# A change to a kernel

A Trainium2 kernel in Tile. Each change is traced through the code before it is run; then its result is given, and at the end why.

## The inputs

From the reference program:

~~~python
D_MODEL = 1024
BATCH = 1
SEQ = 256
DEPTH = 2
HEAD_DIM = 64
GLA_HEADS = 4
GLA_DK = 64
GLA_DV = 128
GLA_GATE_RANK = 16
GLA_GATE_NORM = 16.0
GLA_CHUNK = 64
MOBA_HEADS = 4
MOBA_BLOCK = 256
MOBA_TOPK = 3
MOBA_Q_CHUNK = 16
DSA_HEADS = 4
DSA_TOPK = 256
IDX_HEADS = 8
IDX_DIM = 64
DSA_Q_CHUNK = 64
ROPE_THETA = 500000.0
ROPE_FRACTION = 4
MIX_WIDTH = GLA_HEADS * GLA_DV + MOBA_HEADS * HEAD_DIM + DSA_HEADS * HEAD_DIM
N_EXPERTS = 16
N_GROUPS = 4
EXPERTS_PER_GROUP = N_EXPERTS // N_GROUPS
TOP_K = 2
D_FF = 512
DN_ALPHA = (2 * DEPTH) ** 0.25
DN_BETA = (8 * DEPTH) ** -0.25
LN_EPS = 1e-5
RMS_EPS = 1e-6
IN_WIDTHS = (
    GLA_HEADS * GLA_DK, GLA_HEADS * GLA_DK, GLA_HEADS * GLA_DV, GLA_GATE_RANK, GLA_HEADS * GLA_DV,
    MOBA_HEADS * HEAD_DIM, MOBA_HEADS * HEAD_DIM, MOBA_HEADS * HEAD_DIM,
    DSA_HEADS * HEAD_DIM, DSA_HEADS * HEAD_DIM, DSA_HEADS * HEAD_DIM,
    IDX_HEADS * IDX_DIM, IDX_DIM, IDX_HEADS,
)
IN_WIDTH = sum(IN_WIDTHS)
def setup_inputs(seed: int = 0) -> dict:
    key = jax.random.key(seed)
    ks = jax.random.split(key, 16)
    f32 = jnp.float32
    def normal(k, shape, scale):
        return jax.random.normal(k, shape, f32) * scale
    x = normal(ks[0], (BATCH, SEQ, D_MODEL), 1.0)
    offsets = jax.random.randint(ks[1], (BATCH, 1), 0, 4096, dtype=jnp.int32)
    positions = offsets + jnp.arange(SEQ, dtype=jnp.int32)[None, :]
    w_in = normal(ks[2], (DEPTH, D_MODEL, IN_WIDTH), D_MODEL ** -0.5)
    gla_gate_up = normal(ks[3], (DEPTH, GLA_GATE_RANK, GLA_HEADS * GLA_DK), GLA_GATE_RANK ** -0.5)
    gla_gate_bias = normal(ks[4], (DEPTH, GLA_HEADS * GLA_DK), 0.1)
    gla_norm_gain = 1.0 + normal(ks[5], (DEPTH, GLA_DV), 0.01)
    w_out = normal(ks[6], (DEPTH, MIX_WIDTH, D_MODEL), MIX_WIDTH ** -0.5 * DN_BETA)
    ln_mix_g = 1.0 + normal(ks[7], (DEPTH, D_MODEL), 0.01)
    ln_mix_b = normal(ks[8], (DEPTH, D_MODEL), 0.01)
    router_w = normal(ks[9], (D_MODEL, N_EXPERTS), D_MODEL ** -0.5)
    router_bias = normal(ks[10], (N_EXPERTS,), 0.01)
    w_expert_gate = normal(ks[11], (DEPTH, N_EXPERTS, D_MODEL, D_FF), D_MODEL ** -0.5)
    w_expert_up = normal(ks[12], (DEPTH, N_EXPERTS, D_MODEL, D_FF), D_MODEL ** -0.5)
    w_expert_down = normal(ks[13], (DEPTH, N_EXPERTS, D_FF, D_MODEL), D_FF ** -0.5 * DN_BETA)
    ln_ffn_g = 1.0 + normal(ks[14], (DEPTH, D_MODEL), 0.01)
    ln_ffn_b = normal(ks[15], (DEPTH, D_MODEL), 0.01)
    return {'x': x, 'positions': positions, 'w_in': w_in, 'gla_gate_up': gla_gate_up,
            'gla_gate_bias': gla_gate_bias, 'gla_norm_gain': gla_norm_gain, 'w_out': w_out,
            'ln_mix_g': ln_mix_g, 'ln_mix_b': ln_mix_b, 'router_w': router_w,
            'router_bias': router_bias, 'w_expert_gate': w_expert_gate,
            'w_expert_up': w_expert_up, 'w_expert_down': w_expert_down,
            'ln_ffn_g': ln_ffn_g, 'ln_ffn_b': ln_ffn_b}
def setup_inputs(seed=0):
    import zlib
    import numpy as np
    out = dict(_drawn_inputs(seed))
    spreads = {}
    factors = {'gla_norm_gain': 16.294}
    for name, (base, spread) in spreads.items():
        noise = np.random.default_rng([zlib.crc32(name.encode()), seed]).standard_normal(out[name].shape)
        drawn = base * np.exp(spread * noise) if base else spread * noise
        out[name] = __import__('jax').numpy.asarray(drawn.astype(out[name].dtype))
    for name, factor in factors.items():
        out[name] = (out[name] * factor).astype(out[name].dtype)
    return out
~~~

## The kernel

This version passes the check below. Parts that the changes do not touch are left out, as marked.

~~~python
import math
from contextlib import ExitStack
import concourse.bass as bass
import concourse.tile as tile
from concourse import mybir
from concourse._compat import with_exitstack
F32 = mybir.dt.float32
F32R = mybir.dt.float32r
BF = mybir.dt.bfloat16
I32 = mybir.dt.int32
AF = mybir.ActivationFunctionType
OP = mybir.AluOpType
AX = mybir.AxisListType
P = 128
D = 1024
KT = D // P
L = 256
NT = L // P
DEPTH = 2
IN_W = 3672
E = 16
FF = 512
CAP = 64
ALPHA = (2 * DEPTH) ** 0.25
LN_EPS = 1e-5
RMS_EPS = 1e-6
BIG = 1e30
SENT = -3e38
THETA = 500000.0
TWO_PI = 2.0 * math.pi
CHUNKS = {"I": ([(3088, 584)], (3, 3, 2), (292, 292)), "GV": ([(512, 528)], (3, 3, 2), (264, 264)),
          "GK": ([(0, 512)], (4, 4), (512,)), "S": ([(2320, 512)], (4, 4), (512,)),
          "V": ([(2064, 256), (2832, 256)], (4, 4), (512,)), "M": ([(1552, 512)], (4, 4), (512,)),
          "GG": ([(1040, 512)], (4, 4), (512,))}
ORDER = ("I", "M", "V", "GV", "S", "GK", "GG")
OUT_ORDER = (6, 4, 0, 2)
NFEED = 15
N_T1 = 6
N_T2 = 18
N_T4 = 8
N_SM = 12
N_WS = 3
N_LAST = 2
N_WARM = 8
N_WARM2 = 6
N_DVE = 768
N_P0 = 256
class Order:
    HOP = 100.0
    FAR = 170.0
    NEAR = {"PE": 0.0, "ACT": 0.0, "DVE": 125.0, "POOL": 100.0}
    SETS = {AF.Exp: 0, AF.Ln: 1, AF.Sigmoid: 2, AF.Silu: 3, AF.Sin: 4}
    def __init__(self, nc):
        self.nc = nc
        self.clk = {"PE": 0.0, "ACT": 0.0, "DVE": 0.0, "POOL": 0.0}
        self.ready = {}
        self.banks = [0.0] * 8
        self.held = {}
        self.tasks = []
        self.table = None
        self.pe = _Lane(self, nc.tensor, "PE")
        self.act = _Lane(self, nc.scalar, "ACT")
        self.dve = _Lane(self, nc.vector, "DVE")
        self.pool = _Lane(self, nc.gpsimd, "POOL")
    def when(self, aps):
        return max([self.ready[a.tensor.name][0] for a in aps if a.tensor.name in self.ready], default=0.0) + self.HOP
    def note(self, lane, cost, ins, outs):
# ... lines 68 to 79 left out
    def mark(self, name, lane):
        self.ready[name] = (self.clk[lane], lane)
    def take(self, name):
        self.banks.remove(min(self.banks))
        self.held[name] = 0.0
    def free(self, *aps):
        for a in aps:
            self.banks.append(self.held.pop(a.tensor.name))
    def due(self, want):
        if want is None:
            return 0.0
        if isinstance(want, int):
# ... lines 92 to 97 left out
        if callable(want):
            return 0.0 if want() else None
        if isinstance(want, list):
            return self.when(want)
        return self.when([want])
    def spawn(self, gen):
        t = [gen, None]
        if self._step(t):
            self.tasks.append(t)
    def _step(self, t):
        try:
            t[1] = next(t[0])
            return True
        except StopIteration:
            return False
    def poll(self):
        moved = True
        while moved:
            moved = False
            for t in list(self.tasks):
                d = self.due(t[1])
                if d is not None and d <= self.clk["PE"]:
                    if not self._step(t):
                        self.tasks.remove(t)
                    moved = True
                    break
    def run(self, backbone=None):
        b = [backbone, None]
        alive = backbone is not None
        while alive or (backbone is None and self.tasks):
            self.poll()
            if alive:
                d = self.due(b[1])
                if d is not None and d <= self.clk["PE"]:
                    alive = self._step(b)
                    continue
            dues = [self.due(t[1]) for t in self.tasks + ([b] if alive else [])]
            dues = [d for d in dues if d is not None]
            if not self.tasks and not alive:
                break
            assert dues, "nothing can go on"
            self.clk["PE"] = max(self.clk["PE"], min(dues))
class _Lane:
    def __init__(self, order, eng, lane):
        self.o, self.e, self.lane = order, eng, lane
    def cost(self, name, out, ins, kw):
        def free(a):
            n = 1
            for s in a.shape[1:]:
                n *= s
            return n
# ... lines 149 to 169 left out
        def call(*a, **kw):
            aps = [x for x in list(a) + list(kw.values()) if isinstance(x, bass.AP)]
            out = kw.get("out", a[0] if a else None)
            ins = [x for x in aps if x is not out and x is not kw.get("accum_out")]
            outs = [out] + ([kw["accum_out"]] if "accum_out" in kw else [])
            cost = self.cost(name, out, ins, kw)
            if name == "activation" and a[2] in self.o.SETS and self.o.SETS[a[2]] != self.o.table:
                self.o.table = self.o.SETS[a[2]]
                cost += 1283.0
            self.o.note(self.lane, cost, ins, outs)
            return fn(*a, **kw)
        return call
@with_exitstack
def trunk_kernel(ctx, tc, x, positions, w_in, gate_up, gate_bias, norm_gain, w_out, ln_mix_g, ln_mix_b,
                 router_w, router_bias, w_eg, w_eu, w_ed, ln_ffn_g, ln_ffn_b, out, manual=True, dbg=None):
    nc = tc.nc
    cp = ctx.enter_context(tc.tile_pool(name="cp", bufs=1))
    fp = ctx.enter_context(tc.tile_pool(name="fp", bufs=NFEED))
    wp = ctx.enter_context(tc.tile_pool(name="wp", bufs=1))
    pp = ctx.enter_context(tc.tile_pool(name="pp", bufs=8, space=bass.MemoryType.PSUM))
    ctx.enter_context(tc.manual_schedule())
    od = Order(nc)
    pe, act, dve, pool = od.pe, od.act, od.dve, od.pool
    def dram(a, off, *dims):
        return bass.AP(tensor=a.tensor, offset=a.offset + off, ap=[list(d) for d in dims])
    def bank(name="ps"):
        b = pp.tile([P, 512], F32, name=name, tag="ps")
        od.take(b.tensor.name)
        return b
    def t2(name, shape=(P, 512), dt=F32):
        return wp.tile(list(shape), dt, name=name, tag="t2", bufs=N_T2)
    def t4(name, shape, dt=F32):
        return wp.tile(list(shape), dt, name=name, tag="t4", bufs=N_T4)
    def t1(name, shape, dt=F32):
        return wp.tile(list(shape), dt, name=name, tag="t1", bufs=N_T1)
    def sm(name, n, dt=F32, parts=P):
        return wp.tile([parts, n], dt, name=name, tag="sm", bufs=N_SM)
    def hT4(name, dt):
        return t4(name, (P, 4, L), dt)
    specs = []
    def w_cols(arr, layer, rows, width, r0, nk, cols):
        o = 0
        res = []
        for c, n in cols:
            res.append(((slice(0, nk), slice(o, o + n)), dram(arr, layer * rows * width + r0 * P * width + c,
                                                              [width, P], [P * width, nk], [1, n])))
            o += n
        return res, nk, o
    def w_pair(arr, l, p, rows, width, r0, nk):
        res = []
        for i in range(2):
            res.append(((slice(i * nk, i * nk + nk), slice(0, width)),
                        dram(arr, (l * E + 2 * p + i) * rows * width + r0 * P * width,
                             [width, P], [P * width, nk], [1, width])))
        return res, 2 * nk, width
    for l in range(DEPTH):
        for key in ORDER:
            cols, groups, _ = CHUNKS[key]
            k0 = 0
            for i, nk in enumerate(groups):
                specs.append(((l, key, i), w_cols(w_in, l, D, IN_W, k0, nk, cols)))
                k0 += nk
        for k0 in OUT_ORDER:
            specs.append(((l, "O", k0), w_cols(w_out, l, D, D, k0, 2, [(0, D)])))
        for p in range(E // 2):
            for nm, arr in (("g", w_eg), ("u", w_eu)):
                for i in range(4):
                    specs.append(((l, nm, p, i), w_pair(arr, l, p, D, FF, 2 * i, 2)))
            for k in range(4):
                specs.append(((l, "d", p, k), w_pair(w_ed, l, p, FF, D, k, 1)))
    feed = {}
    issued = [0]
    extra = {(l, nm, 1, i) for l in range(DEPTH) for nm, i in (("g", 1), ("g", 3), ("u", 1), ("u", 3))}
    def more_extra(l):
        for key, (parts, nk, w) in specs:
            if key in extra and key[0] == l:
                ts = [t2("wx") for _ in range(nk)]
                for (ks, cs), src in parts:
                    for i in range(ks.start, ks.stop):
                        nc.sync.dma_start(ts[i], src[:, i - ks.start])
                feed[key] = ts
    def more(n=1):
        for _ in range(n):
            while issued[0] < len(specs) and specs[issued[0]][0] in extra:
                issued[0] += 1
            if issued[0] >= len(specs):
                return
            key, (parts, nk, w) = specs[issued[0]]
            issued[0] += 1
            t = fp.tile([P, nk, w], F32, name="wf", tag="wf")
            for (ks, cs), src in parts:
                nc.sync.dma_start(t[:, ks, cs], src)
            feed[key] = t
    def tap(name, ap):
        if dbg is not None and name in dbg:
            nc.sync.dma_start(dbg[name], ap)
    h = []
    for t in range(NT):
        z = t4("h", (P, D))
        for n in range(2):
            nc.sync.dma_start(z[:, 512 * n:512 * n + 512], dram(x, t * P * D + 512 * n, [D, P], [1, 512]))
        h.append(z)
    def lnvec(arr, l, name):
        g = t4(name, (P, D))
        nc.gpsimd.dma_start(g[0:1], dram(arr, l * D, [D, 1], [1, D]))
        nc.gpsimd.partition_broadcast(g, g[0:1])
        return g
    more(2)
    posi = cp.tile([P, NT], I32, name="posi")
    nc.scalar.dma_start(posi, dram(positions, 0, [1, P], [P, NT]))
    lnr = t1("lnr", (6 * KT + DEPTH, P))
    rw = cp.tile([P, KT, E], F32, name="rw")
    rb = cp.tile([P, E], F32, name="rb")
    gup = cp.tile([17, 256], F32, name="gup")
    def gate_weights(l):
        nc.sync.dma_start(gup[0:16], dram(gate_up, l * 16 * 256, [256, 16], [1, 256]))
        nc.sync.dma_start(gup[16:17], dram(gate_bias, l * 256, [256, 1], [1, 256]))
    for i, (arr, l) in enumerate(((ln_mix_g, 0), (ln_mix_b, 0), (ln_mix_g, 1), (ln_mix_b, 1),
                                  (ln_ffn_g, 0), (ln_ffn_b, 0))):
        nc.sync.dma_start(lnr[i * KT:(i + 1) * KT], dram(arr, l * D, [P, KT], [1, P]))
    nc.sync.dma_start(lnr[6 * KT:6 * KT + DEPTH], dram(norm_gain, 0, [P, DEPTH], [1, P]))
    more(1)
    nc.sync.dma_start(rw, dram(router_w, 0, [E, P], [P * E, KT], [1, E]))
    nc.sync.dma_start(rb, dram(router_bias, 0, [0, P], [1, E]))
    more(1)
    gate_weights(0)
    more(2)
    more(NFEED - 6)
    ones = cp.tile([P, P], F32, name="ones")
    nc.gpsimd.memset(ones, 1.0)
    ident = cp.tile([P, P], F32, name="ident")
    nc.gpsimd.affine_select(out=ident, in_=ones, pattern=[[-1, P]], compare_op=OP.is_equal, fill=0.0,
                            base=0, channel_multiplier=1)
    madd = cp.tile([P, L], F32, name="madd")
# ... lines 304 to 306 left out
    triu = cp.tile([P, P], F32, name="triu")
# ... lines 308 to 310 left out
    trium = cp.tile([P, P], I32, name="trium")
    nc.gpsimd.tensor_copy(trium, triu)
    strict = cp.tile([P, P], BF, name="strict")
# ... lines 314 to 317 left out
    ones_b = cp.tile([P, P], BF, name="ones_b")
    nc.gpsimd.tensor_copy(ones_b, ones)
    iota = cp.tile([P, CAP], F32, name="iota")
    nc.gpsimd.iota(iota, pattern=[[1, CAP]], base=0, channel_multiplier=0, allow_small_or_imprecise_dtypes=True)
    pref = cp.tile([P, E], F32, name="pref")
    nc.gpsimd.iota(pref, pattern=[[-1, E]], base=E, channel_multiplier=0, allow_small_or_imprecise_dtypes=True)
    below = cp.tile([P, 4, 4], I32, name="below")
# ... lines 325 to 328 left out
    mhalf = cp.tile([P, 8], F32, name="mhalf")
    nc.gpsimd.memset(mhalf, -0.5)
    rc = cp.tile([P, NT, 16], F32, name="rc")
    rs = cp.tile([P, NT, 2, 8], F32, name="rs")
    def trig_tables():
        def free():
            return od.clk["DVE"] <= od.clk["PE"] + 300
        yield free
        posf = sm("posf", NT)
        dve.tensor_copy(posf, posi)
        ang = sm("ang", 32)
        ang3 = ang.rearrange("p (s t j) -> p s t j", s=2, t=NT)
        for j in range(8):
            dve.tensor_scalar(ang3[:, 0, :, j], posf, THETA ** (-j / 8.0), None, op0=OP.mult)
        yield free
        turns = sm("turns", 16)
        dve.tensor_scalar(turns, ang[:, 0:16], 1.0 / TWO_PI, None, op0=OP.mult)
        turni = sm("turni", 16, I32)
        dve.tensor_copy(turni, turns)
        dve.tensor_copy(turns, turni)
        yield free
        rest = TWO_PI
        for bits in (5, 9, 10, 24):
            m, ex = math.frexp(rest)
            c = math.floor(m * 2 ** bits) / 2 ** bits * 2.0 ** ex if bits < 24 else rest
            rest -= c
            dve.scalar_tensor_tensor(ang[:, 0:16], turns, -c, ang[:, 0:16], op0=OP.mult, op1=OP.add)
        yield free
        wrap = sm("wrap", 32)
        def wrapped(a, n):
            dve.tensor_scalar(wrap[:, 0:n], a, math.pi, -TWO_PI, op0=OP.is_gt, op1=OP.mult)
            dve.tensor_add(a, a, wrap[:, 0:n])
        wrapped(ang[:, 0:16], 16)
        yield free
        dve.tensor_scalar(wrap[:, 0:16], ang[:, 0:16], -math.pi, TWO_PI, op0=OP.is_lt, op1=OP.mult)
        dve.tensor_add(ang[:, 0:16], ang[:, 0:16], wrap[:, 0:16])
        yield free
        dve.tensor_scalar(ang[:, 16:32], ang[:, 0:16], math.pi / 2, None, op0=OP.add)
        wrapped(ang[:, 16:32], 16)
        dve.tensor_scalar(ang, ang, 3.1415925, -3.1415925, op0=OP.min, op1=OP.max)
        yield ang
        trig = sm("trig", 32)
        act.activation(trig, ang, AF.Sin)
        yield trig
        trig4 = trig.rearrange("p (s t j) -> p s t j", s=2, t=NT)
        for i in range(2):
            dve.tensor_copy(rc[:, :, 8 * i:8 * i + 8], trig4[:, 1])
        dve.tensor_scalar(rs[:, :, 0], trig4[:, 0], -1.0, None, op0=OP.mult)
        dve.tensor_copy(rs[:, :, 1], trig4[:, 0])
    def mm(o, a, b, start=True, stop=True):
        pe.matmul(o, a, b, start=start, stop=stop, skip_group_check=True)
    def tr(o, i):
        pe.transpose(o, i, ident[:i.shape[0], :i.shape[0]])
    cols = cp.tile([P, 6 * KT + DEPTH], F32, name="cols")
    lnT = cols[:, 0:6 * KT].rearrange("p (l g k) -> p l g k", l=3, g=2)
    rwc = cp.tile([P, KT, E], F32, name="rwc")
    rbe = cp.tile([P, E], F32, name="rbe")
# ... lines 386 to 398 left out
        b_ = bank("rw")
# ... lines 400 to 408 left out
    def rope(y, off, nh, t):
        v = y[:, off:off + nh * 64].rearrange("p (h d) -> p h d", d=64)
        sw = bass.AP(tensor=y.tensor, offset=y.offset + off + 8, ap=[y.ap[0], [64, nh], [-8, 2], [1, 8]])
        ra = wp.tile([P, 128], F32, name="ra", tag="rp", bufs=2)[:, 0:nh * 16].rearrange("p (h j) -> p h j", h=nh)
        rb_ = wp.tile([P, 128], F32, name="rb", tag="rp", bufs=2)[:, 0:nh * 16].rearrange("p (h j) -> p h j", h=nh)
        dve.tensor_mul(ra, v[:, :, 0:16], rc[:, t, None, :].to_broadcast([P, nh, 16]))
        dve.tensor_mul(rb_.rearrange("p h (a j) -> p h a j", a=2), sw,
                       rs[:, t, None, :, :].to_broadcast([P, nh, 2, 8]))
        dve.tensor_add(v[:, :, 0:16], ra, rb_)
    def warm(n):
        b_ = bank("warm")
        for i in range(n):
            mm(b_[:, 0:L], ident, madd)
        od.free(b_)
    def split(ps, hi, lo, eng=dve, scale=None):
        if scale is not None:
            act.activation(hi, ps, AF.Copy, scale=scale)
            eng.scalar_tensor_tensor(lo, ps, scale, hi.bitcast(F32), op0=OP.mult, op1=OP.subtract)
            return
        act.activation(hi, ps, AF.Copy)
        eng.tensor_sub(lo, ps, hi.bitcast(F32))
    class Pieces:
        def __init__(self, plan, ahead):
            self.plan, self.ahead, self.made, self.i, self.j = plan, ahead, {}, 0, 0
            self.left = {}
            for key, _, _, _ in plan:
                self.left[key] = self.left.get(key, 0) + 1
# ... lines 436 to 449 left out
        def next(self):
            self.fill()
            r = self.made.pop(self.j)
            self.j += 1
            return r
    def ln_stats(z, mv, st=None):
        if st is None:
            st = sm("st", 12).rearrange("p (a b) -> p a b", a=2)
            for i in range(2):
                dve.bn_stats(st[:, i], z[:, 512 * i:512 * i + 512])
        dve.bn_aggr(mv[:, 0:2], st)
        dve.tensor_scalar(mv[:, 2:3], mv[:, 1:2], LN_EPS, None, op0=OP.add)
        pool.tensor_tensor(mv[:, 3:4], mv[:, 2:3], mhalf[:, 0:1], op=OP.pow)
    def softmax_pv(st, qkT, vt, v0, madds, mixed):
# ... lines 464 to 503 left out
        b_ = bank("pv")
# ... lines 505 to 515 left out
        yield b_
        mixed.extend(t2("mx", (P, 2, L), F32R) for _ in range(2))
        split(pv, *mixed)
        od.free(b_)
        st.add("mix%d" % v0)
    def weight_pieces(l):
        plan = []
        for key in ORDER:
            _, groups, cols = CHUNKS[key]
            for i, nk in enumerate(groups):
                plan += [((l, key, i), kk, cols[0] * j, n) for kk in range(nk) for j, n in enumerate(cols)]
        for k0 in OUT_ORDER:
            plan += [((l, "O", k0), kk, 512 * n, 512) for kk in range(2) for n in range(2)]
        return Pieces(plan, N_WS)
    def halves(l):
        return [hT4("hhi", F32R) for _ in range(2)], [hT4("hlo", F32R) for _ in range(2)]
    def split_t(l, t, z, hhi, hlo, affine):
        for kk in range(2):
# ... lines 534 to 538 left out
            yield b_
            src = b3
            if affine is not None:
                src = t2("hT", (P, 4, P))
                for k in range(4):
                    g_, c_ = (lnT[:, affine, i, 4 * kk + k:4 * kk + k + 1] for i in range(2))
                    if t == 0 or kk == 1:
                        act.activation(src[:, k], b3[:, k], AF.Identity, scale=g_, bias=c_)
                    else:
                        dve.tensor_scalar(src[:, k], b3[:, k], g_, c_, op0=OP.mult, op1=OP.add)
            split(src, hhi[kk][:, :, t * P:(t + 1) * P], hlo[kk][:, :, t * P:(t + 1) * P],
                  pool if affine is not None and t == 0 else dve)
            od.mark(f"hT{l}{t}{kk}", "POOL" if affine is not None and t == 0 else "DVE")
            od.free(b_)
    pieces = weight_pieces(0)
    hhi, hlo = halves(0)
    for t in range(NT):
        od.spawn(split_t(0, t, h[t], hhi, hlo, None))
    pieces.fill()
    od.spawn(trig_tables())
    for l in range(DEPTH):
        done = set()
        lnv = []
        def project(widths, res, groups=((0,), (1,), (2,), (3,), (4,), (5,), (6,), (7,))):
            yield 2 * len(widths)
            ps = [[bank("pj") for _ in widths] for _ in range(NT)]
            for ks in groups:
                ws = []
                for t in range(NT):
                    sl = slice(t * P, (t + 1) * P)
                    for k in ks:
                        yield f"hT{l}{t}{k // 4}"
                        ah, al = hhi[k // 4][:, k % 4, sl], hlo[k // 4][:, k % 4, sl]
                        for j, wd in enumerate(widths):
                            if t == 0:
                                ws.append(pieces.next())
                            hi, lo = ws[(k - ks[0]) * len(widths) + j]
                            o = ps[t][j][:, 0:wd]
                            mm(o, ah, hi, start=k == 0, stop=False)
                            mm(o, ah, lo, start=False, stop=False)
                            mm(o, al, hi, start=False, stop=k == KT - 1)
                            yield None
            res.extend(ps)
        smadd = []
        cmadd = [madd[:, P:], madd]
        def indexer(ps):
            qiT = t4("qiT", (P, 4, L))
            kiT = t1("kiT", (P, L))
            yqs, yks, wi = [], [], []
            for t in range(NT):
                yq = t2("yq")
                yk = wp.tile([P, P], F32, name="yk", tag="yk", bufs=2)
                w_ = sm("wi", 8)
                act.activation(yq[:, 0:292], ps[t][0][:, 0:292], AF.Copy)
                act.activation(yq[:, 292:512], ps[t][1][:, 0:220], AF.Copy)
                dve.tensor_copy(yk[:, 0:64], ps[t][1][:, 220:284])
                dve.tensor_scalar(w_, ps[t][1][:, 284:292], 8.0 ** -0.5, None, op0=OP.mult)
                od.free(*ps[t])
                yqs.append(yq)
                yks.append(yk)
                wi.append(w_)
            for t in range(NT):
                yield yqs[t]
# ... lines 602 to 607 left out
            for t in range(NT):
                tr(b_[:, t * P:(t + 1) * P], yks[t])
            act.activation(kiT, b_[:, 0:L], AF.Copy)
            od.free(b_)
            for t in range(NT):
# ... lines 613 to 616 left out
                for a in range(4):
                    tr(b3[:, a], yqs[t][:, a * P:(a + 1) * P])
                act.activation(qiT[:, :, t * P:(t + 1) * P], b3, AF.Copy)
                od.free(b_)
            yield [qiT, kiT]
# ... lines 622 to 731 left out
        def linear(bq, bk):
# ... lines 733 to 771 left out
            S = []
# ... lines 773 to 845 left out
        def values(ps):
            for t in range(NT):
                v = t2("v")
                act.activation(v, ps[t][0], AF.Copy)
                od.free(ps[t][0])
                vt.append(v)
            done.add("v")
            yield vt
        mixS, mixM, mixG = [], [], []
        def attend(key, deps, res, v0, madds, mixed):
            yield lambda: all(d in done for d in deps)
            yield [res[0]] + list(madds) + vt
            yield from softmax_pv(done, res[0], vt, v0, madds, mixed)
        def gated(ps):
            sgs = []
            for t in range(NT):
                sg = t2("sg", (P, 4, P))
                act.activation(sg, ps[t][0].rearrange("p (h n) -> p h n", h=4), AF.Silu)
                od.free(ps[t][0])
                sgs.append(sg)
            yield lambda: "og" in done
            for t in range(NT):
                yield sgs[t]
                dve.tensor_mul(og[t], og[t], sgs[t])
            mixG.extend(hT4("mxG", F32R) for _ in range(2))
            for t in range(NT):
                yield og[t]
# ... lines 873 to 877 left out
                yield b_
                split(b3, mixG[0][:, :, t * P:(t + 1) * P], mixG[1][:, :, t * P:(t + 1) * P], scale=cols[:, 6 * KT + l:6 * KT + l + 1])
                od.free(b_)
            done.add("mixG")
            act.activation(sm("warm", 1), mhalf[:, 0:1], AF.Sigmoid)
        po = []
        def out_mm(t, n, ah, al, w, first, last):
            sl = slice(t * P, (t + 1) * P)
            mm(po[t][n], ah[:, sl], w[0], start=first, stop=False)
            mm(po[t][n], ah[:, sl], w[1], start=False, stop=False)
            mm(po[t][n], al[:, sl], w[0], start=False, stop=last)
        def backbone():
            sq_, mq_ = [], []
            seen = set()
            for i, key in enumerate(ORDER):
# ... lines 893 to 895 left out
                else:
                    yield from project(CHUNKS[key][2], r, *((((0, 1, 2), (3, 4, 5), (6, 7)),) if i == 0 else ()))
                seen.add(key)
                if key == "I":
                    od.spawn(indexer(r))
# ... lines 901 to 903 left out
                elif key == "GK":
                    od.spawn(linear(*r))
                elif key == "S":
                    od.spawn(qk(r, sq_, "S"))
                elif key == "M":
                    od.spawn(qk(r, mq_, "M"))
                elif key == "V":
                    od.spawn(values(r))
                else:
                    od.spawn(gated(r))
                if key in "SV" and "S" in seen and "V" in seen:
                    od.spawn(attend("S", ("S", "sel", "v"), sq_, 256, smadd, mixS))
                if key in "MV" and "M" in seen and "V" in seen:
                    od.spawn(attend("M", ("M", "v"), mq_, 0, cmadd, mixM))
            n_done = 0
            lnv.extend((lnvec(ln_mix_g, l, "g1"), lnvec(ln_mix_b, l, "b1")))
            for k0 in OUT_ORDER:
                if k0 == 6:
                    yield lambda: "mix256" in done
                    yield mixS
                elif k0 == 4:
                    yield lambda: "mix0" in done
                    yield mixM
                else:
                    yield lambda: "mixG" in done
                    yield mixG
                if not po:
                    yield 4
                    po.extend([bank("po") for _ in range(2)] for _ in range(NT))
                    late = []
                for kk in range(2):
                    k = k0 + kk
                    if k >= 6:
                        ah, al = (m[:, k - 6] for m in mixS)
                    elif k >= 4:
                        ah, al = (m[:, k - 4] for m in mixM)
                    else:
                        ah, al = (m[:, k] for m in mixG)
                    for n in range(2):
                        w = pieces.next()
                        for t in range(NT if n_done < KT - N_LAST else 1):
                            out_mm(t, n, ah, al, w, n_done == 0, n_done == KT - 1)
                        if n_done >= KT - N_LAST:
                            late.append((n, ah, al, w, n_done == KT - 1))
                        yield None
                    n_done += 1
            od.spawn(mixed_in(0))
            for n, ah, al, w, last in late:
                out_mm(1, n, ah, al, w, False, last)
                yield None
# ... lines 954 to 956 left out
        def mixed_in(t):
            if not zT:
                zT.extend(hT4("zT", F32) for _ in range(2))
            for n in range(2):
                yield po[t][n]
                zs = h[t][:, 512 * n:512 * n + 512]
                dve.scalar_tensor_tensor(zs, zs, ALPHA, po[t][n], op0=OP.mult, op1=OP.add)
                od.free(po[t][n])
            ln_stats(h[t], mvs[t])
            dve.tensor_scalar(mvs[t][:, 4:5], mvs[t][:, 0:1], mvs[t][:, 3:4], -1.0, op0=OP.mult, op1=OP.mult)
            for kk in range(2):
# ... lines 968 to 970 left out
                for k in range(4):
                    tr(b3[:, k], h[t][:, (4 * kk + k) * P:(4 * kk + k + 1) * P])
                act.activation(zT[kk][:, :, t * P:(t + 1) * P], b3, AF.Copy)
                od.free(b_)
            yield 1
            pls[t] = bank("lg")
            for k in range(KT):
                mm(pls[t][:, 0:E], zT[k // 4][:, k % 4, t * P:(t + 1) * P], rwc[:, k],
                   start=k == 0, stop=k == KT - 1)
        od.run(backbone())
        for i in range(2):
            tap(f"mS{l}{i}", mixS[i].bitcast(F32))
            tap(f"mM{l}{i}", mixM[i].bitcast(F32))
            tap(f"mG{l}{i}", mixG[i].bitcast(F32))
        od.run()
        more_extra(l)
        g1, b1 = lnv
        lg = sm("lg", 32)
        for t in range(NT):
            dve.scalar_tensor_tensor(lg[:, t * E:(t + 1) * E], pls[t][:, 0:E], mvs[t][:, 3:4], rbe,
                                     op0=OP.mult, op1=OP.add)
            od.free(pls[t])
        sc = sm("sc", 32)
        act.activation(sc, lg, AF.Sigmoid)
        for t in range(NT):
            act.activation(h[t], h[t], AF.Identity, scale=mvs[t][:, 3:4], bias=mvs[t][:, 4:5])
        z = [t4("z", (P, D)) for _ in range(NT)]
        for t in range(NT):
            pool.tensor_mul(z[t], h[t], g1)
            pool.tensor_add(z[t], z[t], b1)
            tap(f"hm{l}{t}", z[t])
        warm(N_WARM)
        sel = sm("sel", 32)
        sel3 = sel.rearrange("p (t e) -> p t e", t=NT)
        sel4 = sel.rearrange("p (g e) -> p g e", e=4)
        dve.tensor_add(sel3, sc.rearrange("p (t e) -> p t e", t=NT), rb[:, None, :].to_broadcast([P, NT, E]))
        sums = sm("sums", 48).rearrange("p (g n) -> p g n", n=6)
        dve.tensor_add(sums[:, :, 0:2], sel4[:, :, 0:2], sel4[:, :, 2:4])
        dve.tensor_add(sums[:, :, 2:4], sel4[:, :, 0::2], sel4[:, :, 1::2])
        rev = bass.AP(tensor=sel.tensor, offset=sel.offset + 3, ap=[sel.ap[0], [4, 8], [-1, 2]])
        dve.tensor_add(sums[:, :, 4:6], sel4[:, :, 0:2], rev)
        gt, ge = (t1(nm, (P, 8, 4, 4)) for nm in ("gt", "ge"))
        xa, xj = (sel4[:, :, :, None].to_broadcast([P, 8, 4, 4]), sel4[:, :, None, :].to_broadcast([P, 8, 4, 4]))
        gs = sm("gs", 8)
        gs3 = gs.rearrange("p (t g) -> p t g", t=NT)
        dve.tensor_reduce(gs, sums, AX.X, OP.max)
        dve.tensor_tensor(gt, xj, xa, op=OP.is_gt)
        top = sm("top", 2 * NT)
        dve.tensor_reduce(top[:, 0:NT], gs3, AX.X, OP.max)
        dve.tensor_tensor(ge, xj, xa, op=OP.is_ge)
        at = sm("at", 8)
# ... lines 1022 to 1024 left out
        dve.copy_predicated(gt, below[:, None].to_broadcast([P, 8, 4, 4]), ge)
        dve.tensor_reduce(top[:, NT:], at3, AX.X, OP.max)
        rank = sm("rank", 32)
        dve.tensor_reduce(rank.rearrange("p (g e) -> p g e", e=4), gt, AX.X, OP.add)
        dve.tensor_tensor(at3, at3, top[:, NT:][:, :, None].to_broadcast([P, NT, 4]), op=OP.is_ge)
        hot = sm("hot", 32, BF)
# ... lines 1031 to 1038 left out
        pos = sm("pos", 32)
        dve.tensor_scalar(pos, hot, -1000.0, 1000.0, op0=OP.mult, op1=OP.add)
        dve.tensor_add(pos, pos, pc[:, 0:32])
        comb = sm("comb", 32)
        comb3 = comb.rearrange("p (t e) -> p t e", t=NT)
        def slots(p):
            G = t1("G", (P, NT, 2, CAP))
            for t in range(NT):
                ps_ = pos[:, t * E + 2 * p:t * E + 2 * p + 2][:, :, None].to_broadcast([P, 2, CAP])
                dve.tensor_tensor(G[:, t], iota[:, None, :].to_broadcast([P, 2, CAP]), ps_, op=OP.is_equal)
            return G
        def gather(p, G):
            xT = t4("xT", (P, KT, P))
            for kk in range(2):
                b_ = bank("xT")
                b3 = b_.rearrange("p (a n) -> p a n", a=4)
                for k in range(4):
                    for t in range(NT):
                        mm(b3[:, k], h[t][:, (4 * kk + k) * P:(4 * kk + k + 1) * P],
                           G[:, t].rearrange("p a b -> p (a b)"), start=t == 0, stop=t == NT - 1)
                for k in range(4):
                    g_, c_ = lnT[:, l, 0, 4 * kk + k:4 * kk + k + 1], lnT[:, l, 1, 4 * kk + k:4 * kk + k + 1]
                    if kk == 0:
                        act.activation(xT[:, 4 * kk + k], b3[:, k], AF.Identity, scale=g_, bias=c_)
                    else:
                        dve.tensor_scalar(xT[:, 4 * kk + k], b3[:, k], g_, c_, op0=OP.mult, op1=OP.add)
                od.free(b_)
            return xT
        def weights(p, G):
            Gw = t1("Gw", (P, NT, 2, CAP))
            for t in range(NT):
                cs_ = comb[:, t * E + 2 * p:t * E + 2 * p + 2][:, :, None].to_broadcast([P, 2, CAP])
                dve.tensor_mul(Gw[:, t], G[:, t], cs_)
            return Gw
        def by_slot(Gw):
            b_ = bank("sT")
            for t in range(NT):
                tr(b_[:, t * P:(t + 1) * P], Gw[:, t].rearrange("p a b -> p (a b)"))
            sT = t1("sT", (P, L))
            act.activation(sT, b_[:, 0:L], AF.Copy)
            od.free(b_)
            return sT
        def scatter(p, yt, sT):
            for t in range(NT):
                for n in range(2):
                    b_ = bank("sc")
                    mm(b_, sT[:, t * P:(t + 1) * P], yt[:, n])
                    zs = z[t][:, 512 * n:512 * n + 512]
                    if p == 0:
                        dve.scalar_tensor_tensor(zs, zs, ALPHA, b_,
                                                 op0=OP.mult, op1=OP.add)
                    else:
                        dve.tensor_add(zs, zs, b_)
                    od.free(b_)
        def overflow():
            with tc.If(rmax > CAP):
                hTo = [hT4("hTo", F32) for _ in range(2)]
                for t in range(NT):
                    for kk in range(2):
                        b_ = bank("tr")
                        b3 = b_.rearrange("p (a n) -> p a n", a=4)
                        for k in range(4):
                            tr(b3[:, k], h[t][:, (4 * kk + k) * P:(4 * kk + k + 1) * P])
                        for k in range(4):
                            act.activation(hTo[kk][:, k, t * P:(t + 1) * P], b3[:, k], AF.Identity,
                                           scale=lnT[:, l, 0, 4 * kk + k:4 * kk + k + 1],
                                           bias=lnT[:, l, 1, 4 * kk + k:4 * kk + k + 1])
                        od.free(b_)
                for e in range(E):
                    gu = {}
                    for nm, arr in (("g", w_eg), ("u", w_eu)):
                        for t in range(NT):
                            gu[nm, t] = bank("gu")
                        for k in range(KT):
                            w = t2("wo")
                            nc.gpsimd.dma_start(w, dram(arr, ((l * E + e) * D + k * P) * FF, [FF, P], [1, FF]))
                            for t in range(NT):
                                mm(gu[nm, t], hTo[k // 4][:, k % 4, t * P:(t + 1) * P], w,
                                   start=k == 0, stop=k == KT - 1)
                    aTs = []
                    for t in range(NT):
                        av = t2("act")
                        act.activation(av, gu["g", t], AF.Silu)
                        dve.tensor_mul(av, av, gu["u", t])
                        od.free(gu["g", t], gu["u", t])
                        b_ = bank("aT")
                        b3 = b_.rearrange("p (a n) -> p a n", a=4)
                        for f in range(4):
                            tr(b3[:, f], av[:, f * P:(f + 1) * P])
                        aT = t2("actT", (P, 4, P))
                        act.activation(aT, b3, AF.Copy)
                        od.free(b_)
                        aTs.append(aT)
                    for n in range(2):
                        py = [bank("y") for _ in range(NT)]
                        for k in range(4):
                            w = t2("wo")
                            nc.gpsimd.dma_start(w, dram(w_ed, ((l * E + e) * FF + k * P) * D + 512 * n, [D, P], [1, 512]))
                            for t in range(NT):
                                mm(py[t], aTs[t][:, k], w, start=k == 0, stop=k == 3)
                        for t in range(NT):
                            zs = z[t][:, 512 * n:512 * n + 512]
                            dve.scalar_tensor_tensor(zs, py[t], over[:, t * E + e:t * E + e + 1], zs,
                                                     op0=OP.mult, op1=OP.add)
                        od.free(*py)
        G = slots(0)
        xT = gather(0, G)
        dve.tensor_mul(comb, hot, sc)
        den = sm("den", NT)
        dve.tensor_reduce(den, comb3, AX.X, OP.add)
        dve.reciprocal(den, den)
        dve.tensor_mul(comb3, comb3, den[:, :, None].to_broadcast([P, NT, E]))
        over = sm("over", 32)
        dve.scalar_tensor_tensor(over, pos, float(CAP), comb, op0=OP.is_ge, op1=OP.mult)
        cnt = sm("cnt", 1)
        dve.tensor_reduce(cnt, pc[:, 2 * E:3 * E], AX.X, OP.max)
        od.free(pc)
        cnti = sm("cnti", 1, I32)
        dve.tensor_copy(cnti, cnt)
        late = None
        rmax = None
        for p in range(E // 2):
            gu = []
            for nm in ("g", "u"):
                b_ = bank("gu")
                for i in range(4):
                    u = feed.pop((l, nm, p, i))
                    for k in (2 * i, 2 * i + 1):
                        for e in range(2):
                            mm(b_[64 * e:64 * e + 64], xT[:, k, 64 * e:64 * e + 64], u[2 * e + k % 2] if type(u) is list else u[:, 2 * e + k % 2],
                               start=k == 0, stop=k == KT - 1)
                    if type(u) is not list:
                        more()
                gu.append(b_)
                if nm == "g":
                    av = t2("act")
                    act.activation(av, b_, AF.Silu)
                    Gw = weights(p, G)
                    if p + 1 < E // 2:
                        G = slots(p + 1)
            dve.tensor_mul(av, av, gu[1])
            od.free(*gu)
            sT = by_slot(Gw)
            if p + 1 < E // 2:
                xT = gather(p + 1, G)
            b_ = bank("aT")
            b3 = b_.rearrange("p (a n) -> p a n", a=4)
            for f in range(4):
                tr(b3[:, f], av[:, f * P:(f + 1) * P])
            aT = t2("actT", (P, 4, P))
            act.activation(aT, b3, AF.Copy)
            od.free(b_)
            if late:
                scatter(*late)
            py = [bank("y") for _ in range(2)]
            for k in range(4):
                u = feed.pop((l, "d", p, k))
                for n in range(2):
                    for e in range(2):
                        mm(py[n][64 * e:64 * e + 64], aT[:, k, 64 * e:64 * e + 64],
                           u[:, e, 512 * n:512 * n + 512], start=k == 0, stop=k == 3)
                more()
            yt = t4("yt", (P, 2, 512))
            act.activation(yt[:, 0], py[0], AF.Copy)
            dve.tensor_copy(yt[:, 1], py[1])
            od.free(*py)
            late = p, yt, sT
            if p == 6:
                overflow()
                g2, b2 = lnvec(ln_ffn_g, l, "g2"), lnvec(ln_ffn_b, l, "b2")
                if l + 1 < DEPTH:
                    gate_weights(l + 1)
            if p == 0:
                rmax = nc.values_load(cnti[0:1, 0:1], min_val=0, max_val=L)
        last = l == DEPTH - 1
        if not last:
            pieces = weight_pieces(l + 1)
            hhi, hlo = halves(l + 1)
            pieces.fill(pool)
        _, yt, sT = late
        sb = {}
        for t in range(NT):
            for n in range(2):
                sb[t, n] = bank("sc")
                mm(sb[t, n], sT[:, t * P:(t + 1) * P], yt[:, n])
        if not last:
            warm(N_WARM2)
        def close(t, z, hhi, hlo, nxt=l + 1, last=last, sb=sb, g2=g2, b2=b2):
            st = sm("st", 12).rearrange("p (a b) -> p a b", a=2)
            mv = sm("mv", 5)
            for n in range(2):
                yield sb[t, n]
                yield "DVE", 100.0
                zs = z[:, 512 * n:512 * n + 512]
                dve.tensor_add(zs, zs, sb[t, n])
                od.free(sb[t, n])
                yield "DVE", 100.0
                dve.bn_stats(st[:, n], zs)
            ln_stats(z, mv, st)
            if not last:
                yield mv
                if t == 0:
                    dve.tensor_scalar(mv[:, 4:5], mv[:, 0:1], mv[:, 3:4], -1.0, op0=OP.mult, op1=OP.mult)
                for n in range(2):
                    zs = z[:, 512 * n:512 * n + 512]
                    if t == 0:
                        act.activation(zs, zs, AF.Identity, scale=mv[:, 3:4], bias=mv[:, 4:5])
                    else:
                        dve.tensor_scalar(zs, zs, mv[:, 0:1], mv[:, 3:4], op0=OP.subtract, op1=OP.mult)
                yield from split_t(nxt, t, z, hhi, hlo, 2)
                pool.tensor_mul(z, z, g2)
                pool.tensor_add(z, z, b2)
            else:
                if t == NT - 1:
                    done.add("stats")
                yield mv
                dve.tensor_scalar(mv[:, 4:5], mv[:, 0:1], mv[:, 3:4], -1.0, op0=OP.mult, op1=OP.mult)
                if t < NT - 1:
                    act.activation(z, z, AF.Identity, scale=mv[:, 3:4], bias=mv[:, 4:5])
                for c, eng, q in (((slice(0, N_P0), pool, nc.sync), (slice(N_P0, D), dve, nc.sync)) if t < NT - 1 else
                                  ((slice(N_DVE, D), pool, nc.scalar),)):
                    if t == NT - 1:
                        act.activation(z[:, c], z[:, c], AF.Identity, scale=mv[:, 3:4], bias=mv[:, 4:5])
                    if eng is dve:
                        yield lambda: "stats" in done
                    eng.tensor_mul(z[:, c], z[:, c], g2[:, c])
                    eng.tensor_add(z[:, c], z[:, c], b2[:, c])
                    q.dma_start(dram(out, t * P * D + c.start, [D, P], [1, c.stop - c.start]), z[:, c])
                if t == NT - 1:
                    for c0 in (0, N_DVE // 2):
                        c = slice(c0, c0 + N_DVE // 2)
                        dve.scalar_tensor_tensor(z[:, c], z[:, c], mv[:, 0:1], g2[:, c], op0=OP.subtract, op1=OP.mult)
                        dve.scalar_tensor_tensor(z[:, c], z[:, c], mv[:, 3:4], b2[:, c], op0=OP.mult, op1=OP.add)
                        nc.sync.dma_start(dram(out, t * P * D + c0, [D, P], [1, N_DVE // 2]), z[:, c])
        for t in range(NT):
            od.spawn(close(t, z[t], hhi, hlo))
# ... lines 1275 to 1277 left out
_INS = ['x', 'positions', 'w_in', 'gla_gate_up', 'gla_gate_bias', 'gla_norm_gain', 'w_out', 'ln_mix_g', 'ln_mix_b',
        'router_w', 'router_bias', 'w_expert_gate', 'w_expert_up', 'w_expert_down', 'ln_ffn_g', 'ln_ffn_b']
def kernel(**inputs):
# ... lines 1281 to 1285 left out
    for name in _INS:
        a = _np.ascontiguousarray(inputs[name])
        arrays[f"in_{name}_dram"] = a
        args.append(nc.dram_tensor(f"in_{name}_dram", a.shape, mybir.dt.from_np(a.dtype), kind="ExternalInput").ap())
    args.append(nc.dram_tensor("out_0_dram", (1, L, D), F32, kind="ExternalOutput").ap())
# ... lines 1291 to 1295 left out
~~~

## The check

Each version is built for the chip and then run in the instruction-level simulator with its race detector on. The run must end, and the outputs must be finite and agree with the reference within bounds. A version can fail by a data race, a semaphore race, a deadlock, NaN or inf, wrong values, a read of memory that it has not written, or a refusal by the build. The simulator fills memory that was never written with NaN and refuses most reads of bytes that still belong to an earlier tile. Tile gives a tile its slot at its first write; tiles of one tag take their slots in the order in which the code first writes them, while other ready work may be reordered; a deadlock over slots is found when the kernel is built. The race detector takes semaphore waits and drains, with what follows from them, as order. Queue order serves between TensorE's matmuls and transposes, except in the row-tile case below; on another engine it does not order a compute instruction's write after an earlier compute instruction's read, whatever the distance. It also counts as data races, when nothing orders them, two engines on one PSUM bank and 32-partition quadrant, reads included; two matmuls from different row tiles of one tiling mode into one bank and quadrant; and two Pool instructions in which different Q7 cores both read or both write the same 16 partitions, the cores being counted from each operand's start partition. A wait on an engine's compute instruction covers its earlier compute instructions. Most reads of SBUF or PSUM bytes last written under another tensor's name are refused, padding included.

## Change 1, to the kernel above

~~~diff
--- before.py
+++ after.py
@@ -35,6 +35,8 @@
 ORDER = ("I", "M", "V", "GV", "S", "GK", "GG")
 OUT_ORDER = (6, 4, 0, 2)
 NFEED = 15
+EXTRA = ((0, "u", 2, "44", 4), (0, "d", 3, "22", 9), (0, "u", 3, "44", 9), (2, "d", 3, "22", 9), (2, "d", 2, "22", 9),
+         (1, "d", 1, "22", 9), (0, "g", 2, "42", 9))
 N_T1 = 6
 N_T2 = 18
 N_T4 = 8
@@ -43,6 +45,7 @@
 N_LAST = 2
 N_WARM = 8
 N_WARM2 = 6
+P_OVER = 6
 N_DVE = 768
 N_P0 = 256
 class Order:
@@ -239,15 +242,23 @@
                 specs.append(((l, "d", p, k), w_pair(w_ed, l, p, FF, D, k, 1)))
     feed = {}
     issued = [0]
-    extra = {(l, nm, 1, i) for l in range(DEPTH) for nm, i in (("g", 1), ("g", 3), ("u", 1), ("u", 3))}
-    def more_extra(l):
-        for key, (parts, nk, w) in specs:
-            if key in extra and key[0] == l:
-                ts = [t2("wx") for _ in range(nk)]
-                for (ks, cs), src in parts:
-                    for i in range(ks.start, ks.stop):
-                        nc.sync.dma_start(ts[i], src[:, i - ks.start])
-                feed[key] = ts
+    extra = {(l, nm, p, i) for l in range(DEPTH) for p, nm, i, _, _ in EXTRA}
+    known = dict(specs)
+    def more_extra(l, step):
+        for p, nm, i, where, when in EXTRA:
+            if when == step:
+                parts, nk, w = known[l, nm, p, i]
+                ts = []
+                for (_, src), tag in zip(parts, where):
+                    if tag == "4":
+                        t = t4("wx", (P, D))
+                        nc.sync.dma_start(t.rearrange("p (a n) -> p a n", n=w), src)
+                        ts += [t[:, 0:512], t[:, 512:1024]]
+                    else:
+                        for j in range(2):
+                            ts.append(t2("wx"))
+                            nc.sync.dma_start(ts[-1], src[:, j] if nk == 4 else src[:, 0, 512 * j:512 * j + 512])
+                feed[l, nm, p, i] = ts
     def more(n=1):
         for _ in range(n):
             while issued[0] < len(specs) and specs[issued[0]][0] in extra:
@@ -558,7 +569,6 @@
     od.spawn(trig_tables())
     for l in range(DEPTH):
         done = set()
-        lnv = []
         def project(widths, res, groups=((0,), (1,), (2,), (3,), (4,), (5,), (6,), (7,))):
             yield 2 * len(widths)
             ps = [[bank("pj") for _ in widths] for _ in range(NT)]
@@ -916,7 +926,6 @@
                 if key in "MV" and "M" in seen and "V" in seen:
                     od.spawn(attend("M", ("M", "v"), mq_, 0, cmadd, mixM))
             n_done = 0
-            lnv.extend((lnvec(ln_mix_g, l, "g1"), lnvec(ln_mix_b, l, "b1")))
             for k0 in OUT_ORDER:
                 if k0 == 6:
                     yield lambda: "mix256" in done
@@ -932,6 +941,7 @@
                     po.extend([bank("po") for _ in range(2)] for _ in range(NT))
                     late = []
                 for kk in range(2):
+                    more_extra(l, n_done)
                     k = k0 + kk
                     if k >= 6:
                         ah, al = (m[:, k - 6] for m in mixS)
@@ -983,8 +993,7 @@
             tap(f"mM{l}{i}", mixM[i].bitcast(F32))
             tap(f"mG{l}{i}", mixG[i].bitcast(F32))
         od.run()
-        more_extra(l)
-        g1, b1 = lnv
+        more_extra(l, 9)
         lg = sm("lg", 32)
         for t in range(NT):
             dve.scalar_tensor_tensor(lg[:, t * E:(t + 1) * E], pls[t][:, 0:E], mvs[t][:, 3:4], rbe,
@@ -994,11 +1003,14 @@
         act.activation(sc, lg, AF.Sigmoid)
         for t in range(NT):
             act.activation(h[t], h[t], AF.Identity, scale=mvs[t][:, 3:4], bias=mvs[t][:, 4:5])
-        z = [t4("z", (P, D)) for _ in range(NT)]
-        for t in range(NT):
-            pool.tensor_mul(z[t], h[t], g1)
-            pool.tensor_add(z[t], z[t], b1)
-            tap(f"hm{l}{t}", z[t])
+        z = []
+        def residual():
+            g1, b1 = lnvec(ln_mix_g, l, "g1"), lnvec(ln_mix_b, l, "b1")
+            z.extend(t4("z", (P, D)) for _ in range(NT))
+            for t in range(NT):
+                pool.tensor_mul(z[t], h[t], g1)
+                pool.tensor_add(z[t], z[t], b1)
+                tap(f"hm{l}{t}", z[t])
         warm(N_WARM)
         sel = sm("sel", 32)
         sel3 = sel.rearrange("p (t e) -> p t e", t=NT)
@@ -1074,15 +1086,20 @@
             b_ = bank("sT")
             for t in range(NT):
                 tr(b_[:, t * P:(t + 1) * P], Gw[:, t].rearrange("p a b -> p (a b)"))
-            sT = t1("sT", (P, L))
-            act.activation(sT, b_[:, 0:L], AF.Copy)
+            sT = t1("sT", (P, L), F32R)
+            ws = sm("ws", 1)
+            dve.tensor_scalar(sT, b_[:, 0:L], 0.0, None, op0=OP.is_gt)
+            dve.tensor_reduce(ws, b_[:, 0:L], AX.X, OP.add)
             od.free(b_)
-            return sT
+            return sT, ws
+        def place(b_, t, n, yt, sT):
+            for i in range(2):
+                mm(b_, sT[:, t * P:(t + 1) * P], yt[n][i], start=i == 0, stop=i == 1)
         def scatter(p, yt, sT):
             for t in range(NT):
                 for n in range(2):
                     b_ = bank("sc")
-                    mm(b_, sT[:, t * P:(t + 1) * P], yt[:, n])
+                    place(b_, t, n, yt, sT)
                     zs = z[t][:, 512 * n:512 * n + 512]
                     if p == 0:
                         dve.scalar_tensor_tensor(zs, zs, ALPHA, b_,
@@ -1176,10 +1193,12 @@
                     Gw = weights(p, G)
                     if p + 1 < E // 2:
                         G = slots(p + 1)
+            if p == 0:
+                residual()
             dve.tensor_mul(av, av, gu[1])
             od.free(*gu)
-            sT = by_slot(Gw)
-            if p + 1 < E // 2:
+            sT, ws = by_slot(Gw)
+            if p + 1 < E // 2 and p != P_OVER:
                 xT = gather(p + 1, G)
             b_ = bank("aT")
             b3 = b_.rearrange("p (a n) -> p a n", a=4)
@@ -1196,14 +1215,19 @@
                 for n in range(2):
                     for e in range(2):
                         mm(py[n][64 * e:64 * e + 64], aT[:, k, 64 * e:64 * e + 64],
-                           u[:, e, 512 * n:512 * n + 512], start=k == 0, stop=k == 3)
-                more()
-            yt = t4("yt", (P, 2, 512))
-            act.activation(yt[:, 0], py[0], AF.Copy)
-            dve.tensor_copy(yt[:, 1], py[1])
+                           u[2 * e + n] if type(u) is list else u[:, e, 512 * n:512 * n + 512],
+                           start=k == 0, stop=k == 3)
+                if type(u) is not list:
+                    more()
+            yt = [[t2("yt", dt=F32R) for _ in range(2)] for _ in range(2)]
+            for n in range(2):
+                split(py[n], *yt[n], scale=ws)
             od.free(*py)
             late = p, yt, sT
-            if p == 6:
+            if p == P_OVER:
+                xT = gather(p + 1, G)
+                scatter(*late)
+                late = None
                 overflow()
                 g2, b2 = lnvec(ln_ffn_g, l, "g2"), lnvec(ln_ffn_b, l, "b2")
                 if l + 1 < DEPTH:
@@ -1220,7 +1244,7 @@
         for t in range(NT):
             for n in range(2):
                 sb[t, n] = bank("sc")
-                mm(sb[t, n], sT[:, t * P:(t + 1) * P], yt[:, n])
+                place(sb[t, n], t, n, yt, sT)
         if not last:
             warm(N_WARM2)
         def close(t, z, hhi, hlo, nxt=l + 1, last=last, sb=sb, g2=g2, b2=b2):
~~~

### Trace

1. The hunks, in order.
- `EXTRA`: seven entries (p, nm, i, where, when); tags "4" (t4) and "2" (t2); steps 4 and 9.
- `P_OVER = 6` names the old constant.
- `more_extra(l, step)`: loads an extra key into t4 tiles `wx` (P, D) or pairs of t2 tiles by `nc.sync.dma_start`.
- `lnv` is removed; `lnvec` of g1 and b1 leaves `backbone`.
- `more_extra(l, n_done)` enters the `OUT_ORDER` loop; `more_extra(l, 9)` follows `od.run()`.
- `residual()`: g1, b1, z[0], z[1] (all t4) are made at p == 0.
- `by_slot`: `sT` becomes an F32R 0/1 mask (t1); `ws` (sm) is a row sum of the PSUM bank.
- `place`: two matmuls per "sc" bank, on yt hi and lo.
- `yt` becomes four F32R t2 tiles, by `split(..., scale=ws)`.
- At `p == P_OVER`: gather(7) and scatter move to just before `overflow()`.

2. Is the indexing of the extras right?
- (0,"u",2,"44"): parts have src [FF,P],[P*FF,2],[1,512] and w = 512. The destination view is (P,2,512). `ts` = e0k0, e0k1, e1k0, e1k1, which matches `u[2 * e + k % 2]`.
- (0,"d",3,"22"): nk = 2, src is (P,1,1024). `ts` = e0n0, e0n1, e1n0, e1n1, which matches `u[2 * e + n]`.
- (0,"g",2,"42"): the first part is t4, the second takes `src[:, j]` with nk == 4.
- `n_done` runs 0 to 7 and equals 4 once. `more` skips keys in `extra`, and list entries call no `more()`.
Every index lands on its intended weights.

3. Is the arithmetic kept? The old scatter computed sum over slots of Gw[token,slot]·y[slot]. `iota == pos` puts at most one token in a slot, so the row sum `ws` over the 256 columns is that token's `comb`. The mask is Gw > 0, and `comb` of a chosen expert is a sigmoid ratio, so positive. An empty slot gives ws = 0 and mask 0. `split` writes hi = ws·py and lo = ws·py − hi. The product mask·(hi+lo) equals the old value.

4. Are the new operands legal, and ordered? `by_slot` now reads its bank twice on DVE only, each with one PSUM input. `split` reads py[n] on ACT, then on DVE; the DVE op reads `hi`, so it waits on ACT and the two never share the bank. `place` has F32R on both operands, `start` on i == 0, and a full 128-partition output per bank. One operand stands out: `t4("wx", (P, D))` is F32 on an HWDGE queue with an F32 source, so no cast is asked, which the Trainium skill, "DMA: Bandwidth & Descriptors", reserves for GpSimd.

5. How many t2 slots (`N_T2 = 18`) are held through the expert loop? Step 9 writes 4+4+4+4 for the four "d" keys and 2 for "g": 18 tiles, the whole pool. They are read as follows.
- g i=2 (2 tiles): p=0 g phase.
- (0,d,3): p=0 down phase, k=3.
- (1,d,1): p=1.
- (2,d,2) and (2,d,3): p=2.

6. Run p=0 by hand.
- After the g matmuls, 16 are held. `av = t2("act")` takes one: 17.
- `aT = t2("actT")` takes one: 18. av's last readers are the four `tr`, so it frees: 17.
- Down matmuls k=0..3 read aT and (0,d,3); afterwards 5 free: 12.
- The four `yt` tiles follow: 16.
No tile here needs a slot held by a later instruction, counting any free slot as usable.

7. Run p=1. Held: 8 (p=2 extras) + 4 (1,d,1) + 4 yt0 = 16. av gives 17, aT gives 18, av frees. `scatter(*late)` frees yt0: 13. Down frees aT and (1,d,1): 8. yt1 gives 12. From p=2 on the count only falls. At p=6 the scatter precedes `overflow()`, so no yt is live at the `If`. The t2 count reaches 18 exactly and does not pass it.

8. How many t4 slots (`N_T4 = 8`) at step 4 in the backbone? h[0], h[1] and mixG[0], mixG[1] are live: 4. Before, g1 and b1 made 6; now wx×2 make 6. zT×2 in `mixed_in` give 8, while mixG is still read by the late matmuls, which need no t4 slot. The matmuls that read `qiT` and the tiles of `qk` and `linear` are in lines left out; the old g1 and b1 occupied the same two slots even earlier, so this window has no greater demand.

9. t4 after `od.run()`. mixG and zT free. Live: h×2, wx(u2)×2 = 4. Step 9 adds wx(u3)×2 and wx(g2)×1: 7. `gather(0, G)` writes xT0: 8. The g phase frees wx(g2): 7. The u phase frees four wx and xT0: h×2 remain. `residual()` writes g1, b1, z0, z1: 6. xT1: 7. g1 and b1 free after Pool: 5. The peak is 8.

10. t4 at p=6 and later. gather(7) comes after the down matmuls, when xT6 is already free: h×2, z×2, xT7 = 5. `hTo`×2 inside the `If`: 7. After it, h is free once the block ends; g2, b2 give z×2, xT7, g2, b2 = 5. `halves` adds 4 after xT7 is free: 8. For layer 1, h is the old z; g2 and b2 are released in `close`. This fits without yt in t4.

11. Does the sync queue block? Step-9 DMAs wait for slots freed by backbone work already issued. The t2 tiles of `Pieces.fill` and most of those of `softmax_pv` are left out; all their printed readers precede `od.run()`'s end. The feed DMAs for p=0 are either earlier on the queue or depend on p=0 matmuls only. With extras removed from the feed order, p=0 needs g0, g1, g3, u0, u1, d0..2: 8 tiles, within `NFEED = 15`.

12. sm (`N_SM = 12`) gains `ws` per trip. Live in the loop: pos, comb, over, cnti until p=0, and one ws, freed at `split`. Before the loop, no new sm tile is made. The count stays below 12. t1 use is unchanged.

13. Is z written before its first read? `residual()` runs at p=0; the first `scatter` (p == 0 branch, ALPHA) runs during p=1. At p=7 `late` is None, so nothing scatters twice; the tail uses `late` from p=7. z's Pool reads of g1 follow `partition_broadcast`, with Tile's waits on the tile.

14. Weighing. No count exceeds its pool: t2 touches 18 of 18 at p=0 and p=1, t4 touches 8 of 8 at xT0 and at `halves`. The riskiest new access is the `aT` write with t2 full; it takes the last slot, and `tr(b3[:, f], av[...])` releases av without needing another. A slot deadlock is the remaining risk, if slots are handed out in a stricter order than free-first under `manual_schedule`; the Trainium skill does not say. The forecast is a pass.

Verdict before the run: it passes the check (chance of passing: 66 in 100).

### Result

The version passed the check.

## Why change 1 passed

A near version deadlocked:

~~~text
DeadlockException: Deadlock detected!
Tile wo_3129 (needed by I-3088, BassTileConditionalBlock from kernel.py::1099) is waiting for a slot of tag 't2' of pool 'wp' (bufs=18); only 4 of that tag's slots are held (by yt_3080, yt_3081, yt_3082, yt_3083), but this control-flow block can't start until as many are free as its body uses.
If the tiles on a line above must be live at the same time, raise bufs= for their tag or give some of them another tag.
  line 1296, in kernel: with tile.TileContext(nc) as tc:
~~~

From that version to this one (the hunks that bear on the fault; 10 others are left out):

~~~diff
--- before.py
+++ after.py
@@ -1209,5 +1225,8 @@
             od.free(*py)
             late = p, yt, sT
-            if p == 6:
+            if p == P_OVER:
+                xT = gather(p + 1, G)
+                scatter(*late)
+                late = None
                 overflow()
                 g2, b2 = lnvec(ln_ffn_g, l, "g2"), lnvec(ln_ffn_b, l, "b2")
~~~

The tightest place is the `t2` tag at `with tc.If(rmax > CAP):`. The rule comes from the message: a control-flow block cannot start until as many slots are free as its body uses.

The body of `overflow()` makes 28 `t2` tiles per expert: 16 + 8 `wo`, 2 `act` and 2 `actT`. The message does not give the slot figure; the deadlock it reports shows that the figure is more than the 14 left when 4 of 18 are held.

In the near version, `overflow()` followed `late = p, yt, sT` directly. The four `yt` tiles of p=6 (`yt_3080` to `yt_3083`) were last read by `scatter(*late)` in p=7, after the block. The block waited for their slots because it can't start until as many are free as its body uses, and their last readers waited for the block. The build found the cycle, so no program resulted.

This version runs `scatter(*late)` and `late = None` before `overflow()`. All readers of the four `yt` tiles come before the block, which meets 18 free slots, and p=7 does not scatter p=6 a second time.

The original kernel also held `yt` across the `If`, but as one `t4` tile: h×2, z×2, xT and yt make 6, and `hTo`×2 makes 8 of `N_T4 = 8`.

On a chip. No chip run of this version is shown, and a pass in the simulator leaves that open.

The trace in hindsight. Step 7 decided it: "no yt is live at the `If`". It did not state the block's slot rule, and step 14 ranked the `aT` write above this place.

One false phrase, step 7: "From p=2 on the count only falls". At p=2 the count rises from 12 to 14 (av, aT), drops to 0, and stands at 4 after yt2.

Steps 8 and 11 rested on left-out lines (`linear`, `fill`, `softmax_pv`). The pass settles step 14's doubt: the build found no deadlock over slots, with `t2` at 18 of 18 and `t4` at 8 of 8 by the trace's count.

To carry over. When a change moves a tile into a tag that a `tc.If` body also allocates from, list the tiles of that tag written before the block and read after it. The block needs the slots for the tiles its body allocates, at most all of that tag's slots, to be free before it starts, so a count of simultaneously live tiles is not enough.
